# A change to a kernel

A Trainium2 kernel in raw Bass. Each change is traced through the code before it is run; then its result is given, and at the end why.

## The inputs

From the reference program:

~~~python
D_MODEL = 1024
BATCH = 1
SEQ = 256
DEPTH = 1
MEM_LEN = 256
MOBA_HEADS = D_MODEL // 128
MOBA_HEAD_DIM = 64
MOBA_WIDTH = MOBA_HEADS * MOBA_HEAD_DIM
MOBA_BLOCK = 256
MOBA_TOPK = 3
MOBA_Q_CHUNK = 32
GLA_HEADS = 4
GLA_VAL_DIM = (D_MODEL // 2) // GLA_HEADS
GLA_KEY_DIM = GLA_VAL_DIM // 2
GLA_K_WIDTH = GLA_HEADS * GLA_KEY_DIM
GLA_V_WIDTH = GLA_HEADS * GLA_VAL_DIM
GLA_GATE_RANK = 16
GLA_GATE_TEMP = 16.0
GLA_CHUNK = 64
MIX_WIDTH = MOBA_WIDTH + GLA_V_WIDTH
IN_SPLITS = (MOBA_WIDTH, MOBA_WIDTH, MOBA_WIDTH, GLA_K_WIDTH, GLA_K_WIDTH, GLA_V_WIDTH, GLA_V_WIDTH, GLA_GATE_RANK)
IN_WIDTH = 3 * MOBA_WIDTH + 2 * GLA_K_WIDTH + 2 * GLA_V_WIDTH + GLA_GATE_RANK
XATTN_HEADS = 4
XATTN_HEAD_DIM = D_MODEL // XATTN_HEADS
D_FF = 4 * D_MODEL
LN_EPS = 1e-5
RMS_EPS = 1e-6
DEEPNORM_ALPHA = (2.0 * DEPTH) ** 0.25
DEEPNORM_BETA = (8.0 * DEPTH) ** -0.25
kernel_name = "hymba_moba_gla_deepnorm_layer"
_drawn_inputs = setup_inputs
def setup_inputs(seed: int = 0) -> dict:
    key = jax.random.key(seed)
    ks = jax.random.split(key, 32)
    f32 = jnp.float32
    def nrm(k, shape, fan_in, gain=1.0):
        return jax.random.normal(k, shape, f32) * (gain * fan_in ** -0.5)
    L = DEPTH
    b = DEEPNORM_BETA
    in_gains = (1.0, 1.0, b, 1.0, 1.0, b, 1.0, 1.0)
    pieces = [nrm(ks[10 + i], (L, D_MODEL, w), D_MODEL, g) for i, (w, g) in enumerate(zip(IN_SPLITS, in_gains))]
    w_in = jnp.concatenate(pieces, axis=-1)
    xkv = jnp.concatenate([nrm(ks[20], (L, D_MODEL, D_MODEL), D_MODEL), nrm(ks[21], (L, D_MODEL, D_MODEL), D_MODEL, b)], axis=-1)
    return {
        "x": jax.random.normal(ks[0], (BATCH, SEQ, D_MODEL), f32),
        "mem": jax.random.normal(ks[1], (BATCH, MEM_LEN, D_MODEL), f32),
        "w_in": w_in,
        "w_gate_up": nrm(ks[2], (L, GLA_GATE_RANK, GLA_K_WIDTH), GLA_GATE_RANK),
        "b_gate": 0.1 * jax.random.normal(ks[3], (L, GLA_K_WIDTH), f32),
        "gla_norm_g": 1.0 + 0.02 * jax.random.normal(ks[4], (L, GLA_VAL_DIM), f32),
        "w_mix_o": nrm(ks[5], (L, MIX_WIDTH, D_MODEL), MIX_WIDTH, b),
        "ln1_g": 1.0 + 0.02 * jax.random.normal(ks[6], (L, D_MODEL), f32),
        "ln1_b": 0.02 * jax.random.normal(ks[7], (L, D_MODEL), f32),
        "w_xq": nrm(ks[8], (L, D_MODEL, D_MODEL), D_MODEL),
        "w_xkv": xkv,
        "w_xo": nrm(ks[9], (L, D_MODEL, D_MODEL), D_MODEL, b),
        "ln2_g": 1.0 + 0.02 * jax.random.normal(ks[22], (L, D_MODEL), f32),
        "ln2_b": 0.02 * jax.random.normal(ks[23], (L, D_MODEL), f32),
        "w_ff1": nrm(ks[24], (L, D_MODEL, D_FF), D_MODEL, b),
        "w_ff2": nrm(ks[25], (L, D_FF, D_MODEL), D_FF, b),
        "ln3_g": 1.0 + 0.02 * jax.random.normal(ks[26], (L, D_MODEL), f32),
        "ln3_b": 0.02 * jax.random.normal(ks[27], (L, D_MODEL), f32),
    }
def setup_inputs(seed=0):
    import zlib
    import numpy as np
    out = dict(_drawn_inputs(seed))
    spreads = {}
    factors = {'w_gate_up': 2.839,
     'b_gate': 7.089,
     'gla_norm_g': 25.296,
     'ln1_g': 2.716,
     'ln1_b': 2.861,
     'ln2_g': 7.664,
     'ln2_b': 7.863,
     'ln3_g': 7.821,
     'ln3_b': 8.73}
    for name, (base, spread) in spreads.items():
        noise = np.random.default_rng([zlib.crc32(name.encode()), seed]).standard_normal(out[name].shape)
        drawn = base * np.exp(spread * noise) if base else spread * noise
        out[name] = __import__('jax').numpy.asarray(drawn.astype(out[name].dtype))
    for name, factor in factors.items():
        out[name] = (out[name] * factor).astype(out[name].dtype)
    return out
~~~

## The kernel

This version passes the check below. Parts that the changes do not touch are left out, as marked.

~~~python
from contextlib import ExitStack
import numpy as np
import concourse.bass as bass
from concourse import mybir
D = 1024
S = 256
P = 128
HA, DA = 8, 64
HG, DK, DV = 4, 64, 128
CHUNK = 64
RANK = 16
HX, DX = 4, 256
# ... lines 13 to 21 left out
N_CONST = C_MASK + len(LEVELS) * P
# ... lines 23 to 27 left out
S_A = {"A11": 0, "A22": 1, "A12": 2, "S3": 3, "S1": 4, "S2": 5, "S4": 6}
# ... lines 29 to 48 left out
def shape_constants():
# ... lines 50 to 52 left out
    early = (q + CHUNK) % P
# ... lines 54 to 60 left out
CHUNKS = [
# ... lines 62 to 124 left out
def build(nc, x, lead, memT, w_in, w_glr, w_gate_up, b_gate, gla_norm_g, w_mix_o, ln1_g, ln1_b, w_xq, w_xkv,
# ... lines 126 to 131 left out
    with ctx:
        def sb(name, shape, dt=f32):
            return ctx.enter_context(nc.sbuf_tensor(name, shape, dt))
        def sem(name):
            return ctx.enter_context(nc.semaphore(name))
# ... lines 137 to 140 left out
        actA_hi, actA_lo = actA[:, 0], actA[:, 1]
# ... lines 142 to 152 left out
        sums = sb("sums", [P, 2 * HA])
# ... lines 154 to 168 left out
        with ExitStack() as first:
            const = first.enter_context(nc.sbuf_tensor("const", [P, N_CONST], f32))
            probs = first.enter_context(nc.sbuf_tensor("probs", [P, HA * 384], f32))
            probsT = first.enter_context(nc.sbuf_tensor("probsT", [P, HA * 384], f32))
            qk = first.enter_context(nc.sbuf_tensor("qk", [P, 2048], f32))
            values = first.enter_context(nc.sbuf_tensor("values", [P, 2048], f32))
# ... lines 175 to 179 left out
        at = dict(const=0, probs=N_CONST)
        at["probsT"] = at["probs"] + HA * 384
        at["qk"] = at["probsT"] + HA * 384
        at["values"] = at["qk"] + 2048
        at["gla"] = at["values"] + 2048
        at["att"] = at["gla"] + 2560
        at["reset"] = at["att"] + 1536
        at["qkdiag"] = at["reset"] + 512
        def shared(name, a, b):
            return again[:, at[name] + a:at[name] + b]
# ... lines 190 to 193 left out
        lev = [qk[:, 1024 + 512 * b:1536 + 512 * b] for b in range(2)] + [probsT[:, 2048:2560], probsT[:, 2560:3072]]
        va = values[:, 0:1024].rearrange("p (t n) -> p t n", t=2)
# ... lines 196 to 201 left out
        memkT = probs[:, 0:2048].rearrange("p (m s) -> p m s", m=8)
        lng = probs[:, 2048:3072]
        memk_halves = [v.rearrange("p (m h s) -> p m h s", m=2, h=2) for v in
                       (probs[:, 0:1024], probs[:, 1024:2048], values[:, 0:1024])]
        memk_halves.append(probsT[:, 0:2048].rearrange("p (m c h s) -> p m c h s", m=2, c=2, h=2)[:, :, 1])
        memv = probsT[:, 0:2048].rearrange("p (t n) -> p t n", t=2)
        lnb = probsT[:, 2048:3072]
        cprobs = qk[:, :].rearrange("p (h t m) -> p h t m", h=HX, t=2)
        mem_hi_pieces = [shared("att", 0, 512), shared("att", 512, 1024), shared("att", 1024, 1536),
                         shared("reset", 0, 512), shared("qkdiag", 0, 512), shared("gla", 2048, 2560),
                         shared("const", C_DIST, C_DIST + 512), shared("const", C_DIST + 512, C_DIST + 1024)]
        mem_pieces = [memkT[:, 2 * h:2 * h + 2, :].rearrange("p m s -> p (m s)") for h in range(HX)] \
            + [memv[:, m, c * 512:(c + 1) * 512] for c in range(2) for m in range(2)]
        mem_lo_pieces = [shared("probs", 512 * h, 512 * h + 512) for h in range(HX)] \
            + [shared("probsT", m * D + c * 512, m * D + (c + 1) * 512) for c in range(2) for m in range(2)]
        cq_hi, cq_lo = shared("values", 0, 2048).rearrange("p (m s) -> p m s", m=8), actB_lo
        cprobsT_hi = shared("gla", 0, 2048).rearrange("p (h m s) -> p h m s", h=HX, m=2)
        cprobsT_lo = actB_hi[:].rearrange("p (h m) s -> p h m s", h=HX)
        yT_half = qk[:, 0:512].rearrange("p (m s) -> p m s", m=4)
        emptied_by = [v.rearrange("p (b n) -> p b n", b=2) for v in (const[:, 384:1408], probs[:, 2048:3072])]
        emptied = emptied_by[0]
        hidden = [qk[:, 1024 * b:1024 * (b + 1)] for b in range(2)]
        hidden_parts = qk[:, :].rearrange("p (b n) -> p b n", b=2)[:, :, 0:512]\
            .rearrange("p b (m t s) -> p b m t s", m=2, t=2)
        flatB = actB[:].rearrange("p r k s -> p (r k s)")
        blocks = [flatB[:, 0:1792], flatB[:, 1792:3584], shared("probsT", 0, 1792)]
        sums_w = probs[:, 0:2048]
        down_hi = [again[:, at["values"]:at["values"] + 3584], w_hi[:, 0].rearrange("p h n -> p (h n)")[:, 0:3584]]
        down_lo = [again[:, at["values"] + 3584:at["values"] + 7168],
                   w_lo[:, 0].rearrange("p h n -> p (h n)")[:, 0:3584]]
        first_product = emptied[:, 0, :]
        first_and_sixth, with_fifth, with_seventh = [sums_w[:, n * 512:(n + 1) * 512] for n in range(1, 4)]
        rows_difference = with_seventh
        mean_diag, minus_ident = sums_w[:, 0:P], sums_w[:, P:2 * P]
        lev_q = [v[:, at:at + 256].rearrange("p (a s) -> p a s", a=4) for at in (0, 256) for v in (reset, qkdiag)]
        wglr_split = shared("probs", 0, 1024).rearrange("p (k n) -> p k n", k=8)
        wglr_parts = wglr_split.rearrange("p k (r h n) -> p k r h n", r=4, h=2)
        wglr_thrice = wglr[:].unsqueeze(2).to_broadcast([P, 8, 3, RANK])
        pair_words = [v[:, 768 * j:768 * (j + 1)].bitcast(u16) for v in (probs, probsT) for j in range(HA // 2)]
        probs_words, planes = pair_words[0:4], pair_words[4:8]
        def by_word(v):
# ... lines 243 to 248 stand in the diff
        bank_full = [sem(f"bank_full{b}") for b in range(8)]
        bank_free = [sem(f"bank_free{b}") for b in range(8)]
        raw_in = [sem(f"raw_in{r}") for r in range(RAW)]
        hi_done = sem("hi_done")
        lo_done = sem("lo_done")
        early_in = [sem(f"early_in{n}") for n in range(len(EARLY_LOADS))]
        wglr_zeroed, wglr_hi, wglr_lo = map(sem, ("wglr_zeroed", "wglr_hi", "wglr_lo"))
        wgu_hi, wgu_lo, glr_hi = map(sem, ("wgu_hi", "wgu_lo", "glr_hi"))
        early_hi, early_lo, first_x_hi = sem("early_hi"), sem("early_lo"), sem("first_x_hi")
        pool_lo = sem("pool_lo")
        rows_used = sem("rows_used")
        wglr_in, wgu_in, const_in, masks_in = map(sem, ("wglr_in", "wgu_in", "const_in", "masks_in"))
        small_in, x_in = sem("small_in"), sem("x_in")
        ln_in = [sem(f"ln_in{n}") for n in range(3)]
        out_done = sem("out_done")
        dve_link, act_link, pool_link = sem("dve_link"), sem("act_link"), sem("pool_link")
        zabs_done, softplus_done, cum_done = map(sem, ("zabs_done", "softplus_done", "cum_done"))
        masked_done = [sem(f"masked_done{r}") for r in range(2)]
        reset_done, att_zeroed, headsel_done, half_done = map(sem, ("reset_done", "att_zeroed", "headsel_done", "half_done"))
        bias_done, score_done, exp_done, prob_done = map(sem, ("bias_done", "score_done", "exp_done", "prob_done"))
        planes_made, probsT_made = sem("planes_made"), sem("probsT_made")
        turned_in = [sem(f"turned_in{j}") for j in range(HA // 2)]
        mix_hi = sem("mix_hi")
        right_done = sem("right_done")
        cright_done, cq_lo_done = sem("cright_done"), sem("cq_lo_done")
        expr_done, gate_done = sem("expr_done"), sem("gate_done")
        expo_done, decay_done, lev_done, qkdiag_done = map(sem, ("expo_done", "decay_done", "lev_done", "qkdiag_done"))
        ssq_done, meansq_done, rms_done, glao_done = map(sem, ("ssq_done", "meansq_done", "rms_done", "glao_done"))
        var_done, rstd_done, ln_done = map(sem, ("var_done", "rstd_done", "ln_done"))
        seeded = sem("seeded")
        yT_lo = sem("yT_lo")
        xT_hi = sem("xT_hi")
        cneg_done, cexp_done, cprob_done = map(sem, ("cneg_done", "cexp_done", "cprob_done"))
        mem_hi, mem_lo, mem_sum = sem("mem_hi"), sem("mem_lo"), sem("mem_sum")
        cq_hi_done, cT_hi_done = sem("cq_hi_done"), sem("cT_hi_done")
        cross_hi = sem("cross_hi")
        sq_done = sem("sq_done")
        up_hi, up_lo, up_full, up_free = map(sem, ("up_hi", "up_lo", "up_full", "up_free"))
        down_raw_hi, down_raw_lo = sem("down_raw_hi"), sem("down_raw_lo")
        t3_in = [sem(f"t3_in{r}") for r in range(2)]
        t2_made, t1_t4_made, wsum_hi, wsum_lo = map(sem, ("t2_made", "t1_t4_made", "wsum_hi", "wsum_lo"))
# ... lines 290 to 306 left out
        def freed(name):
            return bank_free[FILL[name][0]]
# ... lines 309 to 328 left out
        def early_part(act_part, w_part, k0, k1, a, b):
            if a < S:
                return act_part[:, k0:k1, :]
# ... lines 332 to 338 left out
        def _(sp):
            def chunk_source(c, half):
                name, kind, at = CHUNKS[c]
                w = weights[name]
                if kind == "cols":
                    return w[half * 512:(half + 1) * 512, at:at + 512].rearrange("(a p) n -> p a n", p=P)
                return w[at + half * 256:at + (half + 1) * 256, :].rearrange("(a p) n -> p a n", p=P)
# ... lines 346 to 424 left out
        def _(pool):
# ... lines 426 to 429 left out
            pool.memset(reset[:, :].rearrange("p (c s) -> p c s", s=CHUNK)[:, :, 0:1], 0.0).then_inc(reset_done, 1)
# ... lines 431 to 438 left out
            for h in range(HA):
                pool.tensor_scalar(probsT[:, h * 384:(h + 1) * 384], const[:, C_DIST:C_DIST + 384],
                                   SLOPES[h] * DA ** 0.5, None, ALU.mult).then_inc(bias_done, 1)
# ... lines 442 to 481 left out
            def lo_half(u, half):
                cut = slice(half * 1024, (half + 1) * 1024)
                pool.wait_ge(hi_done, hi_count(u))
                pool.tensor_tensor(w_lo[:, 0, 1, cut], half_view(u)[:, cut], w_hi[:, 0, 1, cut].bitcast(f32),
                                   ALU.subtract).then_inc(pool_lo, 1)
# ... lines 487 to 511 left out
            sl = (slice(None), slice(4, 8), slice(0, P))
            pool.tensor_tensor(actA_lo[sl], yT_half, actA_hi[sl].bitcast(f32), ALU.subtract)\
# ... lines 514 to 527 left out
        def _(act):
            def hi(u, dst, chunk=None):
# ... lines 530 to 536 left out
                act.copy(dst, half_view(u)).then_inc(hi_done, 1)
            def hi_half(c, half):
                hi(unit(c, half), w_hi[:, c % 2, half, :], c)
            def evacuate(name, dst, scale=None):
                b = wait_full(act, name)
                if scale is None:
                    return act.copy(dst, b[:, :]).then_inc(freed(name), 1)
                return act.mul(dst, b[:, :], scale).then_inc(freed(name), 1)
            def right(name):
                b = wait_full(act, name)
                dst, scale = block_home[name]
                if scale is None:
                    act.copy(dst, b[:, S:2 * S]).then_inc(right_done, 1)
                else:
                    act.mul(dst, b[:, S:2 * S], scale).then_inc(right_done, 1)
            act.wait_ge(half_done, 1)
            act.copy(diag[:], minus_half[:])
            for n, k0, k1, a, b in EARLY_CUTS[1:]:
                act.wait_ge(early_in[n], 16)
                act.copy(early_part(actA_hi, w_hi, k0, k1, a, b), early_raw[:, k0:k1, a:b]).then_inc(early_hi, 1)
                if n == WGLR_BEHIND and b == EARLY_ROW:
                    act.wait_ge(wglr_in, 16)
                    act.wait_ge(wglr_zeroed, 1)
                    act.copy(wglr_parts[:, :, 0:3, 0, :], wglr_thrice).then_inc(wglr_hi, 1)
# ... lines 561 to 565 left out
            act.copy(glrT[:], bank[4][0:6 * RANK, 0:S]).then_inc(glr_hi, 1)
# ... lines 567 to 569 left out
            act.copy(wgu_split[:], wgu[:]).then_inc(wgu_hi, 1)
# ... lines 571 to 581 left out
                right(f"qa{m}")
            hi_half(3, 1)
            for m in range(4):
                right(f"ka{m}")
            def exps(h):
                for t, (a, b) in enumerate(((0, P), (P, 3 * P))):
                    if t == 0:
                        act.wait_ge(score_done, h + 1)
                    else:
                        wait_out(act, f"score{h}")
                    v = probs[:, h * 384 + a:h * 384 + b]
                    act.activation(v, v, ACT.Exp, bias=negmax[:, 2 * h + t:2 * h + t + 1], scale=-1.0,
                                   accum_out=sums[:, 2 * h + t:2 * h + t + 1]).then_inc(exp_done, 1)
            def exp_r(t):
                b = wait_full(act, f"rg{t}")
                act.activation(sg[:, t, :], b[:, :], ACT.Exp, scale=-1.0).then_inc(expr_done, 1)
            def join_planes(j):
                act.wait_ge(turned_in[j], 16)
                act.copy(by_word(planes[j]), by_plane(probs_words[j])).then_inc(probsT_made, 1)
            hi_half(4, 0)
            evacuate("va0", va[:, 0, :])
            exps(0)
            exps(1)
            hi_half(4, 1)
            exps(2)
            exps(3)
            evacuate("va1", va[:, 1, :])
            hi_half(5, 0)
            hi_half(5, 1)
            exps(4)
            exps(5)
            exp_r(0)
            exps(6)
            exps(7)
            exp_r(1)
            hi(MEM_UNIT, actB_hi[:].rearrange("p a s -> p (a s)"))
            join_planes(0)
            hi_half(6, 0)
            join_planes(1)
            evacuate("vg0", vg[:, 0, :])
            hi_half(6, 1)
# ... lines 623 to 629 stand in the diff
            def seed(bank_at, t, c):
                act.mul(bank_at[:, :], X[:, t, c * 512:(c + 1) * 512], ALPHA).then_inc(seeded, 1)
            def decay(n):
                act.wait_ge(expo_done, n + 1)
                act.activation(expo[n % 2], expo[n % 2], ACT.Exp, scale=1.0 / GATE_TEMP).then_inc(decay_done, 1)
            def memk(h, m):
                evacuate(f"xk{h}{m}", memk_halves[h][:, m].rearrange("p h s -> p (h s)"))
            decay(0)
            join_planes(2)
            evacuate("vg1", vg[:, 1, :])
            join_planes(3)
            act.wait_ge(probsT_made, 2)
            memk(0, 0)
            decay(1)
            memk(0, 1)
            b = wait_full(act, "diag")
            act.copy(diag[:], b[:, 0:8]).then_inc(freed("diag"), 1)
            hi_half(7, 0)
            hi_half(7, 1)
            mix(0, "pv0")
            mix(1, "pv1")
            decay(2)
            memk(1, 0)
            decay(3)
            memk(1, 1)
            hi_half(8, 0)
            decay(4)
            memk(2, 0)
            hi_half(8, 1)
            memk(2, 1)
            decay(5)
            memk(3, 0)
            decay(6)
            memk(3, 1)
            decay(7)
            act.wait_ge(x_in, 16)
            wait_out(act, "xk21")
            seed(bank[FILL["mo00"][0]], 0, 0)
            hi_half(9, 0)
            evacuate("xv00", memv[:, 0, 0:512])
            for r in range(2):
                b = wait_full(act, f"off{r}")
                act.copy(attoff.rearrange("p (f r) s -> p f r s", r=2)[:, :, r, :],
                         b[:, 0:S].rearrange("p (f s) -> p f s", f=2)).then_inc(freed(f"off{r}"), 1)
# ... lines 674 to 691 left out
            def piece(k, name=None):
# ... lines 693 to 699 left out
                act.copy(mem_hi_pieces[k], src).then_inc(mem_hi, 1)
            def xpose(n, name):
                t, c = divmod(n % 4, 2)
                b = wait_full(act, name)
                act.copy(actA_hi[:, 4 * c:4 * c + 4, t * P:(t + 1) * P],
# ... lines 705 to 715 left out
            def cq_right(h, m):
                b = wait_full(act, f"xq{h}{m}")
                act.copy(cprobs[:, h, m, :], b[:, S:2 * S]).then_inc(cright_done, 1)
            def cq(h):
                for m in range(2):
                    wait_out(act, f"xq{h}{m}")
                act.copy(cq_hi[:, 2 * h:2 * h + 2, :], cprobs[:, h]).then_inc(cq_hi_done, 1)
            def cexps(h):
                act.wait_ge(cneg_done, h + 1)
                b = wait_full(act, f"cs{h}")
                for t in range(2):
# ... lines 727 to 729 left out
                    i.then_inc(cexp_done if t == 0 else freed(f"cs{h}"), 1)
            def cT(h):
                b = wait_full(act, f"cpt{h}")
                act.copy(cprobsT_hi[:, h, :, :].rearrange("p m s -> p (m s)"), b[:, :]).then_inc(cT_hi_done, 1)
            def cross(h):
                b = wait_full(act, f"cpv{h}")
                act.copy(actB_hi[:, 2 * h:2 * h + 2, :], b[:, :].rearrange("p (m s) -> p m s", m=2)).then_inc(cross_hi, 1)
# ... lines 737 to 773 left out
            def up_high(p):
# ... lines 775 to 780 left out
                act.copy(w_hi[:, 1, p % 2, :], half_view(u)).then_inc(up_hi, 1)
            def down_high(q):
# ... lines 783 to 792 left out
                act.copy(down_hi[q % 2][:, 0:2048], half_view(u)).then_inc(down_raw_hi, 1)
            def wsum_high(q):
# ... lines 795 to 804 left out
                act.copy(down_hi[q % 2][:, 2048:3584], sums_w[:, 0:1536]).then_inc(wsum_hi, 1)
            def empty(p, m):
# ... lines 807 to 810 left out
                act.copy(emptied_by[p % 2][:, m], bank[UP_BANK[n] if n < 2 else 7][:, :]).then_inc(up_free, 1)
# ... lines 812 to 818 left out
            def hidden_high(p):
# ... lines 820 to 826 left out
                act.copy(blocks[p % 3][:, 0:width], hidden[p % 2][:, first:first + width]).then_inc(a_hi, 1)
            def first_pieces_high():
                wait_out(act, "ht1")
                act.copy(blocks[0][:, 0:384], hidden[0][:, 128:512]).then_inc(first_a_hi, 1)
            def first_sums_high():
                act.wait_ge(asum_made, 1)
                act.copy(blocks[0][:, 384:896], hidden[0][:, 512:1024]).then_inc(a_hi, 1)
            def first_relu(t):
                wait_full(act, f"hid{t}")
                act.activation(emptied[:, t], bank[FILL[f"hid{t}"][0]][:, :], ACT.Relu).then_inc(freed(f"hid{t}"), 1)
            def seed_product(name, src, scale=ALPHA):
                act.mul(bank[P_BANK[name]][:, :], src, scale).then_inc(seeded, 1)
            def first_hidden(t):
# ... lines 840 to 843 left out
                act.copy(hidden_parts[:, :, :, t, :], b[:, :].rearrange("p (b m s) -> p b m s", b=2, m=2))\
                    .then_inc(freed(f"ht{t}"), 1)
# ... lines 846 to 887 left out
            act.copy(first_product, bank[P_BANK["P1"]][:, :]).then_inc(p1_copied, 1)
# ... lines 889 to 905 left out
        def _(dve):
# ... lines 907 to 911 left out
            def lo(u, dst, hi_part):
                dve.wait_ge(hi_done, hi_count(u))
                dve.tensor_tensor(dst, half_view(u), hi_part.bitcast(f32), ALU.subtract).then_inc(lo_done, 1)
# ... lines 915 to 918 left out
            dve.tensor_copy(actA_hi[:, 0:1, :], early_raw[:, 0:1, 0:S]).then_inc(first_x_hi, 1)
            for n, (load, k0, k1, a, b) in enumerate(EARLY_CUTS):
# ... lines 921 to 924 left out
                dve.tensor_tensor(early_part(actA_lo, w_lo, k0, k1, a, b), early_raw[:, k0:k1, a:b],
                                  early_part(actA_hi, w_hi, k0, k1, a, b).bitcast(f32), ALU.subtract).then_inc(early_lo, 1)
                if load == WGLR_BEHIND and b == EARLY_ROW:
                    dve.wait_ge(wglr_hi, 1)
                    dve.tensor_tensor(wglr_parts[:, :, 0:3, 1, :], wglr_thrice, wglr_parts[:, :, 0:3, 0, :].bitcast(f32),
                                      ALU.subtract).then_inc(wglr_lo, 1)
            def left(name):
                b = wait_full(dve, name)
                dve.wait_ge(right_done, block_order.index(name) + 1)
                dst, scale = block_home[name]
                if scale is None:
                    dve.tensor_tensor(dst, b[:, 0:S], dst, ALU.add).then_inc(freed(name), 1)
                else:
                    dve.scalar_tensor_tensor(dst, b[:, 0:S], scale, dst, ALU.mult, ALU.add).then_inc(freed(name), 1)
            low_rows = slice(2 * RANK, 4 * RANK)
            b = wait_full(dve, "glr")
            dve.wait_ge(glr_hi, 1)
            dve.tensor_tensor(glrT[low_rows, :], b[low_rows, 0:S], glrT[low_rows, :].bitcast(f32), ALU.subtract)\
                .then_inc(freed("glr"), 1)
# ... lines 944 to 946 left out
            low_rows = slice(4 * RANK, 6 * RANK)
            dve.wait_ge(wgu_hi, 1)
            dve.tensor_tensor(wgu_split[low_rows, :], wgu[low_rows, :], wgu_split[low_rows, :].bitcast(f32), ALU.subtract)\
# ... lines 950 to 956 left out
            for f in range(2):
                i = dve.tensor_scalar(zlin[:, f * S:(f + 1) * S], b[:, f * S:(f + 1) * S], bgate[:, f:f + 1], None, ALU.add)
                i.then_inc(freed("z") if f == 1 else dve_link, 1)
# ... lines 960 to 965 left out
            link(dve.scalar_tensor_tensor(zlin, zlin, 0.0, zabs, ALU.min, ALU.subtract))
# ... lines 967 to 974 left out
            def score(h):
                b = wait_full(dve, f"score{h}")
                dve.wait_ge(bias_done, h + 1)
                for t, (a, e) in enumerate(((0, P), (P, 3 * P))):
                    i = dve.tensor_tensor_reduce(
                        out=probs[:, h * 384 + a:h * 384 + e], in0=b[:, a:e],
                        in1=probsT[:, h * 384 + a:h * 384 + e], scale=-DA ** -0.5, scalar=3e38,
                        op0=ALU.add, op1=ALU.min, accum_out=negmax[:, 2 * h + t:2 * h + t + 1])
                    i.then_inc(score_done if t == 0 else freed(f"score{h}"), 1)
            def norm(h):
                dve.wait_ge(exp_done, 2 * h + 2)
                link(dve.reciprocal(rsums[:, 2 * h:2 * h + 2], sums[:, 2 * h:2 * h + 2]))
# ... lines 987 to 999 left out
            def silu(t):
# ... lines 1001 to 1005 left out
                dve.tensor_tensor(v, v, b[:, :], ALU.mult).then_inc(freed(f"rg{t}"), 1)
# ... lines 1007 to 1009 left out
            def exponents(n):
# ... lines 1011 to 1014 left out
                    dve.wait_ge(bank_full[FILL["score7"][0]], FILL["score7"][1] + 1)
                if n < len(LEVELS) and LEVELS[n] < CHUNK:
                    w = LEVELS[n]
                    ev = e.rearrange("p (b c w) -> p b c w", c=2, w=w)
                    cv = c4.rearrange("p (b c w) -> p b c w", c=2, w=w)
                    mid = cv[:, :, 0, w - 1:w].to_broadcast([P, 512 // (2 * w), w])
                    link(dve.tensor_tensor(ev[:, :, 0, :], mid, cv[:, :, 0, :], ALU.subtract))
                    dve.tensor_tensor(ev[:, :, 1, :], cv[:, :, 1, :], mid, ALU.subtract).then_inc(expo_done, 1)
                    return
                ev = e.rearrange("p (f c w) -> p f c w", f=2, c=4)
                cv = c4.rearrange("p (f c w) -> p f c w", f=2, c=4)
                def last(c):
                    return cv[:, :, c, CHUNK - 1:CHUNK].to_broadcast([P, 2, CHUNK])
                if n < len(LEVELS):
                    for c in (0, 2):
                        link(dve.tensor_tensor(ev[:, :, c, :], last(c), cv[:, :, c, :], ALU.subtract))
                    link(dve.tensor_copy(ev[:, :, 1, :], cv[:, :, 1, :]))
                    dve.tensor_copy(ev[:, :, 3, :], cv[:, :, 3, :]).then_inc(expo_done, 1)
                else:
                    link(dve.tensor_tensor(ev[:, :, 0, :], last(0), cv[:, :, 0, :], ALU.subtract))
                    link(dve.tensor_tensor(ev[:, :, 0, :], ev[:, :, 0, :], last(1), ALU.add))
                    link(dve.tensor_tensor(ev[:, :, 1, :], last(1), cv[:, :, 1, :], ALU.subtract))
                    link(dve.tensor_copy(ev[:, :, 2, :], cv[:, :, 2, :]))
                    dve.tensor_tensor(ev[:, :, 3, :], cv[:, :, 3, :], last(2), ALU.add).then_inc(expo_done, 1)
            def masked(n):
                w = LEVELS[n]
                own = slice(0, P if w < CHUNK else CHUNK)
                for r, name in enumerate((f"lv{n // 2}", f"lw{n // 2}")):
                    b = wait_full(dve, name)
                    if n == 0:
                        dve.wait_ge(masks_in, 16)
                        dve.wait_ge(att_zeroed, 1)
                    elif n % 2 == 1:
                        dve.wait_ge(masked_done[r], n // 2 + 1)
                    else:
                        wait_out(dve, f"lv{n // 2 - 1}" if r == 0 else f"lw{n // 2 - 1}")
                    i = dve.copy_predicated(
                        att[own, 0:1024].rearrange("p (a r b c w) -> p r a b c w", a=4, r=2, c=2, w=w)[:, r, :, :, 1, :],
                        level_mask(n)[own, :].rearrange("p (b c w) -> p b c w", c=2, w=w)[:, :, 1, :]
                        .unsqueeze(1).to_broadcast([own.stop, 4, 64 // w, w]),
                        b[own, 256 * (n % 2):256 * (n % 2) + 256].rearrange("p (a b w) -> p a b w", a=4, w=w))
                    whole = n % 2 == 1 or n == len(LEVELS) - 1
# ... lines 1057 to 1065 stand in the diff
            lo(MEM_UNIT, actB_lo[:].rearrange(flat), actB_hi[:].rearrange(flat))
            exponents(0)
            lo_half(6, 0)
            lo_half(6, 1)
            exponents(1)
            exponents(2)
            lo_half(7, 0)
            mix(0, "pv0")
            mix(1, "pv1")
            exponents(3)
            lo_half(7, 1)
            masked(0)
            exponents(4)
            masked(1)
            lo_half(8, 0)
            exponents(5)
            lo_half(8, 1)
            exponents(6)
            exponents(7)
            for n in range(2, 6):
                masked(n)
            silu(1)
            masked(6)
            lo_half(9, 0)
            lo_half(9, 1)
            def memk_sum(h):
                wait_out(dve, f"xk{h}1")
                parts = [(0, 1), (1, 2)] if h == 0 else [(0, 2)]
                for a, b in parts:
                    v = memk_halves[h][:, a:b]
                    i = dve.tensor_tensor(memkT[:, 2 * h + a:2 * h + b, :], v[:, :, 0, :], v[:, :, 1, :], ALU.add)
                    if b < 2:
                        link(i)
                i.then_inc(mem_sum, 1)
            memk_sum(0)
            dve.wait_ge(mem_sum, 1)
            memk_sum(1)
            wait_out(dve, "diag")
            b1 = FILL["av1"]
            dve.wait_ge(bank_full[b1[0]], b1[1] + 1)
            for t in range(2):
                b = bank[FILL[f"av{t}"][0]]
                for h in range(HG):
# ... lines 1109 to 1111 left out
                    i.then_inc(dve_link if h < HG - 1 else freed(f"av{t}"), 1)
# ... lines 1113 to 1139 left out
            def normalize(n, t, banks):
# ... lines 1141 to 1144 left out
                cols = [slice(c * 512, (c + 1) * 512) for c in range(2)]
                kept = [X[:, t, c] if n == 0 else b[:, :] for c, (b, _, _) in zip(cols, banks)]
                for v, c, (b, _, free) in zip(kept, cols, banks):
                    dve.scalar_tensor_tensor(v, b[:, :], mv[:, n, t, 0:1], lng[:, c],
                                             ALU.subtract, ALU.mult).then_inc(free, 1)
# ... lines 1150 to 1158 left out
            def front_banks(t, name):
                return [(bank[FILL[f"{name}{t}{c}"][0]],
                         (bank_full[FILL[f"{name}{t}{c}"][0]], FILL[f"{name}{t}{c}"][1] + 1),
                         freed(f"{name}{t}{c}")) for c in range(2)]
            def xpose(n, name):
# ... lines 1164 to 1166 left out
                sl = (slice(None), slice(4 * c, 4 * c + 4), slice(t * P, (t + 1) * P))
                dve.tensor_tensor(actA_lo[sl], b[:, :].rearrange("p (m s) -> p m s", m=4),
                                  actA_hi[sl].bitcast(f32), ALU.subtract).then_inc(freed(name), 1)
# ... lines 1170 to 1177 left out
            def piece(k, name=None):
                src = mem_pieces[k] if name is None else wait_full(dve, name)[:, :]
                dve.wait_ge(mem_hi, k + 1)
                dve.tensor_tensor(mem_lo_pieces[k], src, mem_hi_pieces[k].bitcast(f32), ALU.subtract)\
                    .then_inc(mem_lo if name is None else freed(name), 1)
            def cq_left(h, m):
# ... lines 1184 to 1186 left out
                dve.tensor_tensor(v, b[:, 0:S], v, ALU.add).then_inc(freed(f"xq{h}{m}"), 1)
            def cq(h):
                sl = (slice(None), slice(2 * h, 2 * h + 2), slice(None))
                dve.wait_ge(cq_hi_done, h + 1)
                dve.tensor_tensor(cq_lo[sl], cprobs[:, h], cq_hi[sl].bitcast(f32), ALU.subtract)\
                    .then_inc(cq_lo_done, 1)
            def cT(h):
                b = wait_full(dve, f"cpt{h}")
                dve.wait_ge(cT_hi_done, h + 1)
                dve.tensor_tensor(cprobsT_lo[:, h], b[:, :].rearrange("p (m s) -> p m s", m=2),
                                  cprobsT_hi[:, h].bitcast(f32), ALU.subtract).then_inc(freed(f"cpt{h}"), 1)
# ... lines 1198 to 1213 left out
            def cross(h):
                b = wait_full(dve, f"cpv{h}")
                dve.wait_ge(cross_hi, h + 1)
                dve.tensor_tensor(actB_lo[:, 2 * h:2 * h + 2, :], b[:, :].rearrange("p (m s) -> p m s", m=2),
                                  actB_hi[:, 2 * h:2 * h + 2, :].bitcast(f32), ALU.subtract)\
                    .then_inc(freed(f"cpv{h}"), 1)
            def t2_sum(q):
# ... lines 1221 to 1226 left out
                dve.tensor_tensor(sums_w[:, 0:512], w[:, 1536:2048], w[:, 0:512], ALU.subtract).then_inc(t2_made, 1)
            def t1_t4_sums(q):
                r, w = s_rank(q), half_view(ff_unit("down", q))
                dve.wait_ge(t2_made, r + 1)
                dve.tensor_tensor(sums_w[:, 512:1536].rearrange("p (b n) -> p b n", b=2),
                                  sums_w[:, 0:512].unsqueeze(1).to_broadcast([P, 2, 512]),
                                  w[:, 512:1536].rearrange("p (b n) -> p b n", b=2), ALU.subtract).then_inc(t1_t4_made, 1)
# ... lines 1234 to 1272 left out
            def up_low(p):
                dve.wait_ge(up_hi, p - 1)
                dve.tensor_tensor(w_lo[:, 1, p % 2, :], half_view(ff_unit("up", p)),
                                  w_hi[:, 1, p % 2, :].bitcast(f32), ALU.subtract).then_inc(up_lo, 1)
            def down_low(q):
                dve.wait_ge(down_raw_hi, q + 1)
                dve.tensor_tensor(down_lo[q % 2][:, 0:2048], half_view(ff_unit("down", q)),
                                  down_hi[q % 2][:, 0:2048].bitcast(f32), ALU.subtract).then_inc(down_raw_lo, 1)
            def hidden_piece(q, n):
                return hidden[q % 2][:, n * P:(n + 1) * P]
            def s3_s1_sums(q):
# ... lines 1284 to 1288 left out
                dve.tensor_tensor(v[:, 512:768].rearrange("p (m s) -> p m s", m=2),
                                  hidden_piece(q, 0).unsqueeze(1).to_broadcast([P, 2, P]),
                                  v[:, 128:384].rearrange("p (m s) -> p m s", m=2), ALU.subtract).then_inc(s3_s1_made, 1)
            def s2_sum(q):
                dve.wait_ge(s3_s1_made, q + 1)
                dve.tensor_tensor(hidden_piece(q, 6), hidden_piece(q, 1), hidden_piece(q, 5), ALU.subtract).then_inc(s2_made, 1)
            def s4_sum(q):
                dve.wait_ge(s2_made, q + 1)
                dve.tensor_tensor(hidden_piece(q, 7), hidden_piece(q, 3), hidden_piece(q, 6), ALU.subtract).then_inc(asum_made, 1)
            def wsum_low(q):
# ... lines 1299 to 1302 left out
                dve.tensor_tensor(down_lo[q % 2][:, 2048:3584], sums_w[:, 0:1536],
                                  down_hi[q % 2][:, 2048:3584].bitcast(f32), ALU.subtract).then_inc(wsum_lo, 1)
# ... lines 1305 to 1309 left out
            def hidden_low(p):
                first, width = 512 - N_RAW_A[KINDS[p]] * P, N_A[KINDS[p]] * P
                dve.wait_ge(a_hi, p + 1)
                dve.tensor_tensor(blocks[p % 3][:, 896:896 + width], hidden[p % 2][:, first:first + width],
                                  blocks[p % 3][:, 0:width].bitcast(f32), ALU.subtract).then_inc(a_lo, 1)
            def first_up_low(half):
                dve.wait_ge(up_hi, 1)
                cut = slice(half * 1024, (half + 1) * 1024)
                i = dve.tensor_tensor(w_lo[:, 1, 0, cut], half_view(ff_unit("up", 2))[:, cut],
                                      w_hi[:, 1, 0, cut].bitcast(f32), ALU.subtract)
# ... lines 1320 to 1326 left out
            def first_pieces_low():
                dve.wait_ge(first_a_hi, 1)
                dve.tensor_tensor(blocks[0][:, 896:1280], hidden[0][:, 128:512], blocks[0][:, 0:384].bitcast(f32),
                                  ALU.subtract).then_inc(first_a_lo, 1)
            def first_sums_low():
                dve.wait_ge(a_hi, 1)
                dve.tensor_tensor(blocks[0][:, 1280:1792], hidden[0][:, 512:1024], blocks[0][:, 384:896].bitcast(f32),
                                  ALU.subtract).then_inc(a_lo, 1)
# ... lines 1335 to 1350 left out
            dve.tensor_tensor(rows_difference, X[:, 1, 0:512], X[:, 0, 0:512], ALU.subtract).then_inc(difference_made, 1)
# ... lines 1352 to 1399 left out
            def centred(t, a, b, name):
                v = bank[P_BANK[name]][:, a % 512:a % 512 + b - a]
                dve.scalar_tensor_tensor(v, v, mv[:, 2, t, 0:1], ln3_rows[:, a:b],
                                         ALU.subtract, ALU.mult).then_inc(corner_mid, 1)
# ... lines 1404 to 1415 left out
            dve.tensor_tensor(b, with_seventh, b, ALU.subtract).then_inc(corner_done, 1)
# ... lines 1417 to 1435 left out
        def _(pe):
# ... lines 1437 to 1443 left out
            def three(dst, stat, mov, start, stop, on=False):
                pe.matmul(dst, stat[0], mov[0], start=start, stop=False, skip_group_check=on)
                pe.matmul(dst, stat[0], mov[1], start=False, stop=False, skip_group_check=on)
                return pe.matmul(dst, stat[1], mov[0], start=False, stop=stop, skip_group_check=on)
            def turn(dst, src, first):
                return pe.matmul(dst, src, ident, start=first, stop=True, is_transpose=True, skip_group_check=True)
# ... lines 1450 to 1453 left out
            A, B = (actA_hi, actA_lo), (actB_hi, actB_lo)
# ... lines 1455 to 1485 left out
            def high(c, dst, k, m, act=actA):
                pe.matmul(dst[:, :].rearrange("p (h s) -> p h s", h=2), weight(c, k, m * P, (m + 1) * P)[0],
                          act[:, :, k, :], start=k == 0, stop=False, skip_group_check=True)
            def low(c, dst, k, m, act=actA):
                return pe.matmul(dst[:, S:2 * S], weight(c, k, m * P, (m + 1) * P)[1], act[:, 0, k, :],
# ... lines 1491 to 1494 left out
            def low_rank(a):
                pe.wait_ge(wglr_lo, 1)
                pe.wait_ge(early_lo, early_count(a + 4, S))
                for k in range(a, a + 4):
                    pe.matmul(b[:, 0:S], wglr_split[:, k, :], actA_hi[:, k, :], start=k == 0, stop=False)
                    i = pe.matmul(b[:, 0:S], wglr_split[:, k, :], actA_lo[:, k, :], start=False, stop=k == 7)
# ... lines 1501 to 1503 left out
            for m in range(4):
                if m % 2 == 0:
                    pe.wait_ge(early_hi, early_count(1, EARLY_ROW if m else S + 256) - 1)
                pe.matmul(banks[m][:, 0:S], weight(0, 0, m * P, (m + 1) * P)[0], actA_hi[:, 0, :],
                          start=True, stop=False, skip_group_check=True)
            pe.wait_ge(early_lo, early_count(1, S))
            for m in range(4):
                pe.matmul(banks[m][:, S:2 * S], weight(0, 0, m * P, (m + 1) * P)[0], actA_lo[:, 0, :],
# ... lines 1512 to 1565 left out
            def scores(pair):
                names = [f"score{2 * pair + r}" for r in range(2)]
                banks = [begin(name) for name in names]
                for c, at, first, keys in ((0, 64, 0, 128), (1, 0, 0, 64), (1, 192, P, 256), (0, 128, P, 192)):
                    for r in range(2):
                        own = slice(64 * r, 64 * r + 64)
                        i = pe.matmul(banks[r][64 * c:64 * c + 64, first:first + keys], qaT[own, pair, at:at + 64],
                                      kaT[own, pair, 0:keys], start=True, stop=True)
                        if at == 128:
# ... lines 1575 to 1585 left out
            def level(n):
# ... lines 1587 to 1590 left out
                for a in range(4):
                    t, f = divmod(a, 2)
                    for c in range(2 if LEVELS[n] < CHUNK else 1):
                        for r in range(2):
                            own, at = slice(64 * r, 64 * r + 64), f * S + t * P + 64 * c
                            i = pe.matmul(banks[r][64 * c:64 * c + 64, half + a * 64:half + (a + 1) * 64],
                                          lev[n % 4][own, at:at + 64], lev_q[n % 4][own, 2 * f + t, :], start=True, stop=True)
                            if a == 3 and c == 1 and (n % 2 == 1 or n == len(LEVELS) - 1):
                                i.then_inc(full(names[r]), 1)
            wait_lo(pe, MEM_UNIT)
            def off():
                pe.wait_ge(lev_done, 2 * len(LEVELS) + 2)
                banks = [begin("off0"), begin("off1")]
                for f in range(2):
                    for r in range(2):
                        v = lev[3][64 * r:64 * r + 64, f * S:(f + 1) * S]
                        for c in range(2):
                            own = slice(64 * c, 64 * c + 64)
                            i = pe.matmul(banks[r][own, f * P:(f + 1) * P], v[:, own], v[:, P:S], start=True, stop=True)
                        if f == 1:
                            i.then_inc(full(f"off{r}"), 1)
            def memory_keys(h, m):
                c, at = 6 + h // 2, 2 * (h % 2) + m
                b = begin(f"xk{h}{m}")
                for k in range(8):
                    if at == 0 and k % 4 == 0:
                        wait_hi(unit(c, k // 4))
                    high(c, b, k, at, actB)
                for k in range(8):
                    if at == 0 and k % 4 == 0:
                        wait_lo(pe, unit(c, k // 4))
                    i = low(c, b, k, at, actB)
                i.then_inc(full(f"xk{h}{m}"), 1)
            two_blocks(6, 0, ["xk00", "xk01"], actB)
            for name in ["va0", "va1"]:
                wait_out(pe, name)
            b = begin("diag")
            pe.wait_ge(qkdiag_done, 1)
            pe.wait_ge(headsel_done, 2)
            for t in range(2):
                for f in range(2):
                    k = 4 * t + 2 * f
                    for c in range(2):
                        at = f * S + t * P + 64 * c
                        i = pe.matmul(b[64 * c:64 * c + 64, k:k + 2], qkdiag[:, at:at + 64], headsel[:],
                                      start=True, stop=True)
            i.then_inc(full("diag"), 1)
            pe.wait_ge(probsT_made, HA // 2)
            for n in range(2):
                b = begin(f"pv{n}")
# ... lines 1641 to 1649 stand in the diff
            level(0)
            level(1)
            two_blocks(6, 2, ["xk10", "xk11"], actB)
            memory_keys(2, 0)
            memory_keys(2, 1)
            memory_keys(3, 0)
            memory_keys(3, 1)
            for n in range(2, 6):
                level(n)
            tokens(8, 0, B, "xv00")
            level(6)
            off()
            tokens(8, 1, B, "xv01")
            for name in ("vg0", "vg1", "off0", "off1", "lv3", "lw3"):
                wait_out(pe, name)
            for t in range(2):
                b = begin(f"av{t}")
                for h in range(HG):
                    c = slice(h * DV, (h + 1) * DV)
                    if t == 1:
                        pe.matmul(b[:, c], attoff[:, h, :], vg[:, 0, c], start=True, stop=False)
                    i = pe.matmul(b[:, c], attT[:, t, h, :], vg[:, t, c], start=t == 0, stop=True)
                i.then_inc(full(f"av{t}"), 1)
            mo = ["mo00", "mo01", "mo10", "mo11"]
            wait_out(pe, "pv0")
            wait_out(pe, "pv1")
            def transpose_gla():
                for t in range(2):
                    b = begin(f"gt{t}")
                    pe.wait_ge(glao_done, 4 * t + 4)
                    for h in range(HG):
                        i = pe.transpose(b[:, h * P:(h + 1) * P], vg[:, t, h * DV:(h + 1) * DV], ident)
                    i.then_inc(full(f"gt{t}"), 1)
            rows(9, 0, A, mo, 0, 0, between={(3, 0): transpose_gla})
            wait_out(pe, "gt0")
            wait_out(pe, "gt1")
            rows(10, 1, A, mo, 4, 0)
            def transpose_x(n, t, name, halves=(0, 1)):
                for c in halves:
                    b = begin(f"{name}{t}{c}")
                    pe.wait_ge(ln_done, 4 * n + 2 * t + c + 1)
# ... lines 1691 to 1714 left out
            def cvalues(h):
                b = begin(f"cpv{h}")
                wait_out(pe, f"cpt{h}")
                for d in range(2):
                    for m in range(2):
                        k, at = 4 + 2 * (h // 2) + m, h % 2 * DX + d * P
                        i = three(b[:, d * S:(d + 1) * S],
                                  [v[:, at:at + P] for v in (mem_hi_pieces[k], mem_lo_pieces[k])],
# ... lines 1723 to 1763 left out
            def up_block(p, m, between=None):
# ... lines 1765 to 1778 left out
                for k in range(8):
                    if m == 0 and k == 0:
                        pe.wait_ge(up_lo, p - 1)
                    i = pe.matmul(b[:, S:2 * S], lo[:, k, m * P:(m + 1) * P], actA_hi[:, k, :],
                                  start=False, stop=k == 7, skip_group_check=True)
                i.then_inc(up_full, 1)
            def operands(q, a, b):
                at = S_A[a]
# ... lines 1787 to 1796 left out
                cut_a, cut_b = slice(at * P, (at + 1) * P), slice(at_b * 512, (at_b + 1) * 512)
# ... lines 1798 to 1883 left out
~~~

## The check

Each version is built for the chip and then run in the instruction-level simulator with its race detector on. The run must end, and the outputs must be finite and agree with the reference within bounds. A version can fail by a data race, a semaphore race, a deadlock, NaN or inf, wrong values, a read of memory that it has not written, or a refusal by the build. The simulator fills memory that was never written with NaN and refuses most reads of bytes that still belong to an earlier tile. The race detector takes semaphore waits and drains, with what follows from them, as order. Queue order serves between TensorE's matmuls and transposes, except in the row-tile case below; on another engine it does not order a compute instruction's write after an earlier compute instruction's read, whatever the distance. It also counts as data races, when nothing orders them, two engines on one PSUM bank and 32-partition quadrant, reads included; two matmuls from different row tiles of one tiling mode into one bank and quadrant; and two Pool instructions in which different Q7 cores both read or both write the same 16 partitions, the cores being counted from each operand's start partition. A wait on an engine's compute instruction covers its earlier compute instructions. Most reads of SBUF or PSUM bytes last written under another tensor's name are refused, padding included.

## Change 1, to the kernel above

~~~diff
--- before.py
+++ after.py
@@ -243,6 +243,12 @@
             return v.rearrange("p (h n x) -> p h x n", h=2, x=2)
         def by_plane(v):
             return v.rearrange("p (h x n) -> p h x n", h=2, x=2)
+        def in_order(act_part, n):
+            v = act_part[:, 2 * n:2 * n + 2, :]
+            return [v[:, :, 0:P].rearrange("p m (h s) -> p m h s", h=2), v[:, :, P:S]]
+        def in_bank(b):
+            v = b[:, :].rearrange("p (m s) -> p m s", m=2)
+            return [v[:, :, 0:P].rearrange("p m (h s) -> p m h s", h=2)[:, :, ::-1, :], v[:, :, P:S]]
         def level_mask(n):
             return const[:, C_MASK + n * P:C_MASK + (n + 1) * P].bitcast(i32)
         bank = [ctx.enter_context(nc.psum_tensor(f"bank{b}", [P, 512], f32)) for b in range(8)]
@@ -623,7 +629,10 @@
             def mix(n, name):
                 b = wait_full(act, name)
                 if name.startswith("pv"):
-                    dst = actA_hi[:, 2 * n:2 * n + 2, :]
+                    parts, sums = in_order(actA_hi, n), in_bank(b)
+                    act.copy(parts[0], sums[0]).then_inc(mix_hi, 1)
+                    act.copy(parts[1], sums[1]).then_inc(mix_hi, 1)
+                    return
                 else:
                     dst = actA_hi[:, 4:8, (n - 2) * P:(n - 1) * P]
                 act.copy(dst, b[:, :].rearrange("p (m s) -> p m s", m=dst.shape[1])).then_inc(mix_hi, 1)
@@ -1057,9 +1066,15 @@
                     i.then_inc(freed(name) if whole else masked_done[r], 1)
             def mix(n, name):
                 b = wait_full(dve, name)
-                dve.wait_ge(mix_hi, n + 1)
-                sl = (slice(None), slice(2 * n, 2 * n + 2), slice(None)) if n < 2 else \
-                    (slice(None), slice(4, 8), slice((n - 2) * P, (n - 1) * P))
+                if n < 2:
+                    parts, his, sums = in_order(actA_lo, n), in_order(actA_hi, n), in_bank(b)
+                    dve.wait_ge(mix_hi, 2 * n + 2)
+                    for t in range(2):
+                        i = dve.tensor_tensor(parts[t], sums[t], his[t].bitcast(f32), ALU.subtract)
+                    i.then_inc(freed(name), 1)
+                    return
+                dve.wait_ge(mix_hi, n + 3)
+                sl = (slice(None), slice(4, 8), slice((n - 2) * P, (n - 1) * P))
                 hi_part = actA_hi[sl]
                 dve.tensor_tensor(actA_lo[sl], b[:, :].rearrange("p (m s) -> p m s", m=hi_part.shape[1]),
                                   hi_part.bitcast(f32), ALU.subtract).then_inc(freed(name), 1)
@@ -1641,9 +1656,8 @@
                 for h in range(4 * n, 4 * n + 4):
                     r = slice(64 * (h % 2), 64 * (h % 2) + 64)
                     c = (h // 2 - 2 * n) * S
-                    for to, at, end in ((c + CHUNK, 0, CHUNK), (c, CHUNK, P), (c + P, P, S)):
-                        pe.matmul(b[r, to:to + end - at], va[:, 0, h * DA:(h + 1) * DA],
-                                  probsT[:, h * 384 + at:h * 384 + end], start=True, stop=at < P)
+                    pe.matmul(b[r, c:c + S], va[:, 0, h * DA:(h + 1) * DA], probsT[:, h * 384:h * 384 + S],
+                              start=True, stop=False)
                     i = pe.matmul(b[r, c + P:c + S], va[:, 1, h * DA:(h + 1) * DA],
                                   probsT[:, h * 384 + S:h * 384 + 384], start=False, stop=True)
                 i.then_inc(full(f"pv{n}"), 1)
~~~

### Trace

1. The diff, hunk by hunk.
- Hunk 1 adds `in_order` (two views of `act_part[:, 2n:2n+2, :]`) and `in_bank` (two views of a PSUM bank, the first with `[:, :, ::-1, :]`).
- Hunk 2: ScalarE `mix` for `pv0`, `pv1` becomes two copies into `actA_hi`, each incrementing `mix_hi`.
- Hunk 3: VectorE `mix` for n < 2 becomes two subtractions into `actA_lo` after `mix_hi >= 2n+2`. For n >= 2 the wait becomes `n + 3`.
- Hunk 4: in the `pv{n}` banks, three `start=True` matmuls per head become one of 256 columns with `start=True, stop=False`.

2. Layout, old against new. With CHUNK = 64, P = 128, S = 256, the old triples were (c+64, 0, 64), (c, 64, 128) and (c+128, 128, 256). So `probsT` columns 0:64 went to bank columns c+64:c+128, columns 64:128 to c:c+64, and 128:256 stayed in place. The new matmul puts `probsT[:, h*384:h*384+256]` at c:c+256 unchanged. Bank columns c:c+64 now hold what belongs at c+64:c+128, and the reverse.

3. Does `in_bank` undo this? `v[p, m, s]` is bank column 256m + s. The first view is `[p, m, h, s]` with h reversed, so element (m, 0, s) reads column 256m + 64 + s and (m, 1, s) reads 256m + s. `in_order` writes (m, h, s) to `actA_hi[:, 2n+m, 64h+s]`. Destination column s therefore receives the product of `probsT` column 64 + s, as in the old second triple. Destination column 64 + s receives `probsT` column s, as in the old first triple. In the matmul loop c = (h//2 − 2n)·256: h = 0, 1 give 0, h = 2, 3 give 256, and for n = 1 h = 4, 5 give 0, h = 6, 7 give 256. This matches m = 0, 1. The values land where they did.

4. Accumulation bits. For h = 0 the output is partitions 0:64, columns 0:256. `start=True` clears the bank's bits on quadrants 0 and 1, then sets them on columns 0:256. The next matmul, `start=False`, covers 128:256 and adds. For h = 1 the same happens on partitions 64:128, quadrants 2 and 3. For h = 2 the start clears the bits of quadrants 0 and 1 again, but h = 0 is finished. The Trainium skill's page "PSUM — Partial Sum Buffer" states that only bits are cleared, not data, and that matmuls complete in program order. The last head, h = 7, writes partitions 64:128, columns 256:512, then adds on 384:512. The output of 256 fp32 columns fits one bank, and all 128 × 512 elements are written.

5. Is the group left open? Columns c:c+128 now get a start and no stop of their own. The group is closed by `stop=True` on the narrower `b[r, c + P:c + S]`, before the next start on those quadrants, so each zero region sees start, then stop. Neither matmul carries `skip_group_check`, while `high`/`low`, a wide start followed by a narrower continuation, carry it. Those lines also interleave groups and leave a stop far behind the start. Whether the group check compares exact column ranges is not shown in the printed lines, so this stays an open risk of refusal.

6. Is the reversed operand legal? `sums[0]` has dim 0 as the partition step and three free dims: steps 256, −64, 1 with counts 2, 2, 64, starting at column 64. The lowest column read is 0 and the highest is 256 + 64 + 63 = 383, inside the bank row. The encoding holds four step/count pairs with a 16-bit step, and a backward later step was measured on VectorE SBUF reads. The Trainium skill does not say whether ScalarE or a PSUM read was tried with one. `tensor_tensor` takes three 3-D patterns, which three free dims fill exactly. Only `sums[t]` is in PSUM. `his[t]` is in SBUF, so the one-PSUM-input rule holds.

7. `mix_hi` counted by hand. ScalarE: `mix(0, "pv0")` gives 1, 2 and `mix(1, "pv1")` gives 3, 4. The else branch for n = 2, 3 gives 5, 6, provided the calls in the omitted lines are one each, as the old wait `n + 1` implies. VectorE waits 2 for n = 0, 4 for n = 1, 5 for n = 2 and 6 for n = 3. Each value is exactly the count after the copy needed. One engine increments, one at a time, so each wait is met by one particular increment. Other waiters on `mix_hi` do not appear in the printed lines.

8. Two engines on one bank. VectorE reads `pv0`'s bank only after `mix_hi >= 2`, which covers both ScalarE copies from it. ScalarE's `pv1` copies can overlap VectorE's `pv0` reads, but `begin("pv1")` is either another bank or waits on `freed("pv0")`. Both readers start behind `wait_full`, which follows the last matmul's `full(f"pv{n}")`.

9. Neighbours on ScalarE. The two copies write columns 0:128 and 128:256 of rows 2n, 2n+1 of `actA_hi`, which are disjoint, and both only read the bank. Both sit behind the same `wait_full` that guarded the single copy, so TensorE's earlier reads of `actA_hi` are ordered as before: the `pv` matmuls follow them in the TensorE queue and `full` covers them.

10. Neighbours on VectorE. The t = 0 and t = 1 subtractions write disjoint columns of `actA_lo`, and neither reads what the other writes. Only t = 1 increments `freed(name)`. Is t = 0's bank read ordered before the refill, and its write before TensorE's read? The check states that a wait on an engine's compute instruction covers its earlier compute instructions. The refill waits on `freed`, and `wait_out(pe, "pv0")`, `wait_out(pe, "pv1")` precede `rows(9, 0, A, ...)`. `freed` still rises once per fill, so the `FILL` counts hold.

11. Removed code. The inner loop of three matmuls carried no wait and no increment. `pe.wait_ge(probsT_made, HA // 2)` and `wait_out(pe, "va0")`, `"va1"` remain ahead of the reads. The `probsT` bytes read are the same 0:256 per head, written under that name by `join_planes`. No allocation is added.

12. Weighing. Steps 2 to 4 show the same values in the same places, step 7 shows matching counts, and steps 8 to 10 show every new access ordered. No fault is certain on the printed lines. Two possible refusals remain: the group check in step 5 and the negative step in step 6. The riskiest new access is VectorE's t = 0 read of the bank, which has no increment of its own. It is closed in front by `dve.wait_ge(mix_hi, 2 * n + 2)` and behind by `i.then_inc(freed(name), 1)`. The forecast is a pass.

Verdict before the run: it passes the check (chance of passing: 80 in 100).

### Result

The version passed the check. It also gave the right result on a Trainium2 chip.

## Why change 1 passed

A near version failed with a data race:

~~~text
PsumBankConflict: PSUM bank conflict (core 0): DVE READ(bank6) and the earlier Activation READ(bank6) both use PSUM bank 6, partitions 0-31, and nothing orders them: the earlier instruction is Activation instruction #84 and engine DVE is only synchronized with Activation instructions through #83.
Prior Instruction I-557 : ACT TensorCopy out=[dt.float32r@actA_set+128:[[4096, 128], [256, 2], [1, 128]]] in=[dt.float32@bank6_set+128:[[512, 128], [256, 2], [1, 128]]]  update:S[mix_hi]++1
[cut]
~~~

From that version to this one:

~~~diff
--- before.py
+++ after.py
@@ -1069,6 +1069,6 @@
                 if n < 2:
                     parts, his, sums = in_order(actA_lo, n), in_order(actA_hi, n), in_bank(b)
+                    dve.wait_ge(mix_hi, 2 * n + 2)
                     for t in range(2):
-                        dve.wait_ge(mix_hi, 2 * n + t + 1)
                         i = dve.tensor_tensor(parts[t], sums[t], his[t].bitcast(f32), ALU.subtract)
                     i.then_inc(freed(name), 1)
~~~

The change splits each `pv` evacuation into two ScalarE copies and two VectorE subtractions, all reading one PSUM bank. The check counts two engines on one bank and 32-partition quadrant as a race, reads included. The Trainium skill's page "PSUM — Partial Sum Buffer" agrees: a ScalarE read beside a VectorE read raises a collision even on disjoint columns.

The line `dve.wait_ge(mix_hi, 2 * n + 2)` keeps this right. It waits for 2 at n = 0 and 4 at n = 1, so both copies from the bank finish before VectorE's first read.

The near version waited `2 * n + t + 1` inside the loop. At t = 0 that is 1 or 3, covering only the first copy. That protects the `his[0]` data but not the bank. The message names I-557, writing `actA_set+128` from `bank6_set+128` in runs of 128: the second copy, `act.copy(parts[1], sums[1])`. VectorE was synchronized through #83, one short of #84. The VectorE reader is cut from the message; it is likely the t = 0 subtraction.

Before the change, one copy per bank and the wait `n + 1` gave the same protection. Values hold because `[:, :, ::-1, :]` undoes the 64-column swap.

The trace in hindsight. Steps 7 and 8 decided it: the waits 2 and 4 cover both ScalarE copies from the bank.

The 383 of step 6 is right, since that step speaks of `sums[0]` alone.

The result settles both open doubts. The start closed by a narrower `stop=True` was accepted (step 5), and the reversed PSUM read (step 6) built and gave right values on the chip.

Steps resting on left-out lines include step 7 (calls for n = 2, 3), step 8 (`begin`, `wait_full`), step 9 (order of TensorE's earlier `actA_hi` reads) and step 10 (`wait_out`, `FILL`).

To carry over. When one evacuation of a PSUM bank is split into several instructions and a second engine is to read the same bank after them, check that the second engine's first read waits for the last of them, not only for the piece whose output it consumes. Disjoint columns of one bank and quadrant still conflict, reads included.
